# A change to a kernel

A Trainium2 kernel in Tile. Each change is traced through the code before it is run; then its result is given, and at the end why.

## The inputs

From the reference program:

~~~python
D_MODEL = 1024
BATCH = 1
SEQ = 1024
DEPTH = 1
D_MIX = D_MODEL
D_CONV = D_MIX // 2
D_RET = D_MIX - D_CONV
N_RET_HEADS = 4
RET_HEAD_DIM = D_RET // N_RET_HEADS
CONV_WIDTH = 31
CHUNK = 128
D_FF = ((8 * D_MODEL // 3 + 255) // 256) * 256
D_PLE = 256
ROPE_BASE = 10000.0
EPS = 1e-6
D_IN = 2 * D_CONV + 4 * D_RET
kernel_name = "hymba_conformer_retention_block"
_drawn_inputs = setup_inputs
def setup_inputs(seed: int = 0) -> dict:
    key = jax.random.key(seed)
    ks = jax.random.split(key, 20)
    f32 = jnp.float32
    def nrm(k, shape, scale):
        return jax.random.normal(k, shape, f32) * scale
    def gain(k, shape):
        return 1.0 + 0.01 * jax.random.normal(k, shape, f32)
    L = DEPTH
    return {
        "x": nrm(ks[0], (BATCH, SEQ, D_MODEL), 1.0),
        "p": nrm(ks[1], (DEPTH, BATCH, SEQ, D_PLE), 1.0),
        "mix_pre_norm": gain(ks[2], (L, D_MODEL)),
        "w_in": nrm(ks[3], (L, D_MODEL, D_IN), D_MODEL ** -0.5),
        "conv_dw_w": nrm(ks[4], (L, CONV_WIDTH, D_CONV), CONV_WIDTH ** -0.5),
        "conv_dw_b": nrm(ks[5], (L, D_CONV), 0.01),
        "conv_ln_w": gain(ks[6], (L, D_CONV)),
        "conv_ln_b": nrm(ks[7], (L, D_CONV), 0.01),
        "w_out": nrm(ks[8], (L, D_MIX, D_MODEL), D_MIX ** -0.5),
        "mix_post_norm": gain(ks[9], (L, D_MODEL)),
        "ffn_pre_norm": gain(ks[10], (L, D_MODEL)),
        "w_ffn_gate": nrm(ks[11], (L, D_MODEL, D_FF), D_MODEL ** -0.5),
        "w_ffn_up": nrm(ks[12], (L, D_MODEL, D_FF), D_MODEL ** -0.5),
        "w_ffn_down": nrm(ks[13], (L, D_FF, D_MODEL), D_FF ** -0.5),
        "ffn_post_norm": gain(ks[14], (L, D_MODEL)),
        "w_ple_gate": nrm(ks[15], (L, D_MODEL, D_MODEL), D_MODEL ** -0.5),
        "w_ple_proj": nrm(ks[16], (L, D_PLE, D_MODEL), D_PLE ** -0.5),
        "ple_post_norm": gain(ks[17], (L, D_MODEL)),
    }
def setup_inputs(seed=0):
    import zlib
    import numpy as np
    out = dict(_drawn_inputs(seed))
    spreads = {}
    factors = {'mix_pre_norm': 12.188,
     'conv_dw_b': 15.701,
     'conv_ln_w': 36.962,
     'conv_ln_b': 38.432,
     'mix_post_norm': 32.619,
     'ffn_pre_norm': 39.768,
     'ffn_post_norm': 175.449,
     'ple_post_norm': 200.0}
    for name, (base, spread) in spreads.items():
        noise = np.random.default_rng([zlib.crc32(name.encode()), seed]).standard_normal(out[name].shape)
        drawn = base * np.exp(spread * noise) if base else spread * noise
        out[name] = __import__('jax').numpy.asarray(drawn.astype(out[name].dtype))
    for name, factor in factors.items():
        out[name] = (out[name] * factor).astype(out[name].dtype)
    return out
~~~

## The kernel

This version passes the check below.

~~~python
import math
from contextlib import ExitStack
import concourse.bass as bass
import concourse.tile as tile
from concourse import mybir
from concourse._compat import with_exitstack
F32 = mybir.dt.float32
F32R = mybir.dt.float32r
AF = mybir.ActivationFunctionType
ALU = mybir.AluOpType
P = 128
S = 1024
D = 1024
NT = S // P
KC = D // P
HALF = 512
NC = 4
NH = 4
TAPS = 31
DFF = 2816
NM = DFF // P
NH_D = NM // 2
EPS = 1e-6
WARM = 15
GAMMA = [1.0 - 2.0 ** (-5.0 - h) for h in range(NH)]
V_CW = 0
V_CB = NC * TAPS
V_LW = V_CB + NC
V_LB = V_LW + NC
V_MW = V_LB + NC
V_N = V_MW + KC
C_ID = 0
C_TRI = P
C_GP = 2 * P
C_GK = C_GP + NH
C_GQ = C_GK + NH
C_GQ2 = C_GQ + NH
C_MH = C_GQ2 + NH
C_N = C_MH + NT
@with_exitstack
def block_kernel(ctx: ExitStack, tc: tile.TileContext, a, out):
    nc = tc.nc
    const = ctx.enter_context(tc.tile_pool(name="const", bufs=1))
    wp = ctx.enter_context(tc.tile_pool(name="wp", bufs=4))
    io = ctx.enter_context(tc.tile_pool(name="io", bufs=3))
    act = ctx.enter_context(tc.tile_pool(name="act", bufs=9))
    sm = ctx.enter_context(tc.tile_pool(name="sm", bufs=4))
    ps_b = ctx.enter_context(tc.tile_pool(name="ps_b", bufs=4, space=bass.MemoryType.PSUM))
    ps_m = ctx.enter_context(tc.tile_pool(name="ps_m", bufs=4, space=bass.MemoryType.PSUM))
    dram = ctx.enter_context(tc.tile_pool(name="dram", bufs=1, space=bass.MemoryType.DRAM))
    def bank(pool=None):
        pool = pool or ps_m
        nm = "bb" if pool is ps_b else "mb"
        return pool.tile([P, HALF], F32, name=nm, tag=nm)
    def tmp():
        return io.tile([P, HALF], F32, name="tmp", tag="tmp", bufs=3)
    def wb_half(name, c):
        w = io.tile([P, HALF], F32, name="wbh", tag="wbh", bufs=1)
        bcast_row(w, a[name][c * HALF:(c + 1) * HALF])
        return w
    def ring(name):
        return wp.tile([P, S], F32R, name=name, tag="w", bufs=9)
    def small(n=1, name="st", bufs=6):
        return sm.tile([P, n], F32, name=name, tag=f"{name}{n}", bufs=bufs)
    def slot(dt, name):
        return act.tile([P, 4 * S], dt, name=name, tag="act")
    def rows(t):
        return [t[:, i * S:(i + 1) * S] for i in range(4)]
    def halves(t):
        return t.rearrange("p (k x) -> p k x", k=KC)
    def f32(t):
        return t.bitcast(F32)
    cst = const.tile([P, C_N], F32, name="cst")
    vec = const.tile([P, V_N], F32, name="vec")
    junk = const.tile([P, HALF], F32, name="junk")
    ssa = const.tile([P, NT], F32, name="ssa")
    ident = cst[:, C_ID:C_ID + P]
    tri = cst[:, C_TRI:C_TRI + P]
    def split(dst_hi, dst_lo, src, pool_lo=False):
        nc.scalar.copy(out=dst_hi, in_=src)
        eng = nc.gpsimd if pool_lo else nc.vector
        eng.tensor_tensor(out=dst_lo, in0=src, in1=f32(dst_hi), op=ALU.subtract)
    def mm3(ps, sh, sl, mh, ml, first, last, again=False):
        nc.tensor.matmul(ps, lhsT=sh, rhs=mh, start=first, stop=False, skip_group_check=again)
        nc.tensor.matmul(ps, lhsT=sh, rhs=ml, start=False, stop=False, skip_group_check=again)
        nc.tensor.matmul(ps, lhsT=sl, rhs=mh, start=False, stop=last, skip_group_check=again)
    def load_split(src, dst_hi, dst_lo, pool_lo=False, raw=None):
        if raw is None:
            raw = wp.tile(list(src.shape), F32, name="raw", tag="raw", bufs=2)
        nc.sync.dma_start(out=raw, in_=src)
        split(dst_hi, dst_lo, raw, pool_lo)
    order = []
    A_BLOCK = {}
    def add_block(b):
        A_BLOCK[b] = len(order)
        order.append(a["w_in"][b])
    B_, K_, Q_, G_ = 4, 12, 8, 20
    for c in range(2):
        add_block(B_ + c)
        add_block(c)
        if c == 0:
            first_v = len(order)
            order += [a["w_v"][j] for j in range(4)]
    for h in range(NH):
        add_block(K_ + h)
        add_block(Q_ + h)
        if h < 2:
            add_block(B_ + h + 2)
            add_block(h + 2)
        elif h == 2:
            add_block(G_)
    for h in range(1, NH):
        add_block(G_ + h)
    n_pool = len(order)
    first_out = len(order)
    order += [a["w_out"][c, j] for c in range(2) for j in range(4)]
    NPAIR = NM // 2
    first_ple = len(order)
    order += [a["w_ple_gate"][c, j] for c in range(2) for j in range(4)]
    early = slot(F32R, "early")
    units = {}
    made = [0]
    def buffers(i):
        if i < 2:
            r = rows(early)
            return r[2 * i], r[2 * i + 1]
        return [ring("w" + n) for n in "hl"]
    def prepare(upto):
        while made[0] < min(upto, len(order)):
            i = made[0]
            src = order[i]
            with tc.high_priority(offset=400 if i > 5 else 0):
                hi, lo = [b.rearrange("p (k x) -> p k x", k=src.shape[1]) for b in buffers(i)]
                if i > 1:
                    load_split(src, hi, lo)
                else:
                    for k in (slice(0, 4), slice(4, KC)):
                        load_split(src[:, k, :], hi[:, k, :], lo[:, k, :])
            units[i] = hi, lo
            made[0] += 1
    def unit(i):
        prepare(min(i + 4, first_ple) if i < first_ple else i + 4)
        return units[i]
    def rsqrt_mean(ss, n, scale, bias=EPS):
        ms = small(n, "ms")
        nc.gpsimd.tensor_scalar(out=ms, in0=ss, scalar1=scale, scalar2=bias, op0=ALU.mult, op1=ALU.add)
        r = small(n, "rs")
        nc.gpsimd.tensor_tensor(out=r, in0=ms, in1=cst[:, C_MH:C_MH + n], op=ALU.pow)
        return r
    def sumsq(src, dst):
        ss = small(1, "ss")
        nc.scalar.activation(out=dst, in_=src, func=AF.Square, accum_out=ss)
        return ss
    def to_features(src, t, dst):
        c0 = (t % 4) * P
        for g in range(2):
            ps = bank()
            for j in range(4):
                k = 4 * g + j
                nc.tensor.transpose(ps[:, j * P:(j + 1) * P], src[:, k * P:(k + 1) * P], ident)
            split(dst[0][:, 4 * g:4 * g + 4, c0:c0 + P], dst[1][:, 4 * g:4 * g + 4, c0:c0 + P],
                  ps.rearrange("p (k x) -> p k x", k=4))
    def tile_mm(ps, parts, ws, t):
        cs = slice((t % 4) * P, (t % 4 + 1) * P)
        src_hi, src_lo = parts[t // 4]
        for j in range(4):
            hi, lo = ws[j]
            for i in range(2):
                k = 2 * j + i
                mm3(ps, src_hi[:, k, cs], src_lo[:, k, cs], hi[:, i, :], lo[:, i, :], k == 0, k == KC - 1)
    def block_mm(w, src):
        hi, lo = w
        ps = bank(ps_b)
        for k in range(KC):
            mm3(ps, hi[:, k, :], lo[:, k, :], src[0][:, k, :], src[1][:, k, :], k == 0, k == KC - 1)
        return ps
    HS = [slice(0, HALF), slice(HALF, S)]
    def bcast_row(dst, src):
        nc.sync.dma_start(out=dst, in_=src.partition_broadcast(P))
    pT = rows(slot(F32R, "pT"))
    pws = rows(slot(F32R, "pw"))
    pw = [r.rearrange("p (k x) -> p k x", k=2) for r in pws]
    R = [slot(F32R, "R0"), slot(F32R, "R1")]
    A = [slot(F32, f"A{i}") for i in range(3)]
    hs = [(halves(R[0]), halves(R[1]))]
    yc = slot(F32, "yc")
    v = halves(A[0])
    cosT, sinT, *u_rows = rows(A[1])
    kT_, qT_, kd_, sg_ = rows(A[2])
    r8 = const.tile([P, NT], F32, name="r8")
    ones = u_rows[1][:, 0:P]
    nc.gpsimd.memset(ones, 1.0)
    nc.scalar.copy(out=junk[:, 0:1], in_=ones[:, 0:1])
    warm = bank()
    for _ in range(WARM):
        nc.tensor.matmul(warm[:, 0:P], lhsT=ones, rhs=ones, start=True, stop=True)
    xr = rows(yc) + rows(A[0])
    sq = [kT_[:, h_] for h_ in HS]
    sums_ = qT_, sg_
    pe_d = dram.tile([NT, P, D], F32, name="pe_d")
    def pe_tiles(c, ts):
        for t in ts:
            ts_ = slice(t * P, (t + 1) * P)
            pe = bank(ps_b)
            for k in range(2):
                mm3(pe, pT[k][:, ts_], pT[2 + k][:, ts_], pw[c][:, k, :], pw[2 + c][:, k, :], k == 0, k == 1)
            o = tmp()
            nc.scalar.copy(out=o, in_=pe)
            nc.scalar.dma_start(out=pe_d[t][:, HS[c]], in_=o)
    def load_x(hf, ks=range(KC)):
        for k in ks:
            nc.sync.dma_start(out=xr[k][:, HS[hf]], in_=a["xT"][k][:, HS[hf]])
    def squares(hf):
        acc = sums_[0][:, HS[hf]]
        for k in range(KC):
            o = acc if k == 0 else sq[k % 2]
            nc.scalar.activation(out=o, in_=xr[k][:, HS[hf]], func=AF.Square)
            if k:
                nc.vector.tensor_tensor(out=acc, in0=acc, in1=o, op=ALU.add)
    def row_scales(hf):
        ss = bank()
        acc = sums_[0][:, HS[hf]]
        for t in range(4):
            nc.tensor.matmul(ss[:, t:t + 1], lhsT=acc[:, t * P:(t + 1) * P], rhs=ones[:, 0:1], start=True, stop=True)
        ms = small(4, "ms")
        nc.vector.tensor_scalar(out=ms, in0=ss[:, 0:4], scalar1=1.0 / D, scalar2=EPS, op0=ALU.mult, op1=ALU.add)
        r = r8[:, 4 * hf:4 * hf + 4]
        nc.gpsimd.tensor_tensor(out=r, in0=ms, in1=cst[:, C_MH:C_MH + 4], op=ALU.pow)
        diag = kd_[:, HS[hf]]
        for t in range(4):
            nc.vector.tensor_scalar(out=diag[:, t * P:(t + 1) * P], in0=ident, scalar1=r[:, t:t + 1], scalar2=None,
                                    op0=ALU.mult)
        yield
        ps = bank()
        nc.tensor.matmul(ps, lhsT=ones, rhs=diag, start=True, stop=True)
        yield ps
    def normed(hf, rb):
        for k in range(KC):
            x_ = xr[k][:, HS[hf]]
            nc.vector.scalar_tensor_tensor(out=x_, in0=x_, scalar=vec[:, V_MW + k:V_MW + k + 1], in1=rb,
                                           op0=ALU.mult, op1=ALU.mult)
            split(hs[hf][0][:, k, :], hs[hf][1][:, k, :], x_)
    load_split(a["p"][0], pT[0], pT[2])
    load_split(a["w_ple_proj"][0], pw[0], pw[2])
    load_split(a["p"][1], pT[1], pT[3], raw=sg_)
    nc.sync.dma_start(out=cst, in_=a["cst"])
    load_x(0)
    nc.sync.dma_start(out=vec, in_=a["vec"])
    raw = u_rows[0].rearrange("p (k x) -> p k x", k=2)
    nc.sync.dma_start(out=raw, in_=a["w_ple_proj"][1])
    load_x(1)
    pe_tiles(0, range(4))
    squares(0)
    split(pw[1], pw[3], raw)
    pe_tiles(0, range(4, 8))
    scales = row_scales(0)
    next(scales)
    prepare(2)
    pe_tiles(1, range(2))
    rb = next(scales)
    pe_tiles(1, range(2, 8))
    normed(0, rb)
    squares(1)
    prepare(6)
    nc.sync.dma_start(out=cosT, in_=a["cosT"])
    nc.sync.dma_start(out=sinT, in_=a["sinT"])
    R += [slot(F32R, "R2"), slot(F32R, "R3")]
    hs.append((halves(R[2]), halves(R[3])))
    yrow = rows(yc) + [None] * NH
    wv = [unit(first_v + j) for j in range(4)]
    def v_tile(t):
        ps = bank(ps_b)
        tile_mm(ps, hs, wv, t)
        nc.scalar.copy(out=v[:, t, :], in_=ps)
    taps = []
    chains = []
    def step(n=4):
        for _ in range(min(n, len(taps))):
            taps.pop(0)()
        for c in list(chains):
            if next(c, c) is c:
                chains.remove(c)
    def glu(c):
        u = u_rows[c % 2]
        wb_, wa = unit(A_BLOCK[B_ + c]), unit(A_BLOCK[c])
        for hf in range(2):
            if c == 0 and hf == 0:
                acc = [bank(ps_b) for _ in range(2)]
                for k in range(KC):
                    for n, w in enumerate((wb_, wa)):
                        mm3(acc[n], w[0][:, k, :], w[1][:, k, :], hs[0][0][:, k, :], hs[0][1][:, k, :], k == 0, k == KC - 1)
                scales = row_scales(1)
                next(scales)
                b_, a_ = acc
            else:
                b_ = block_mm(wb_, hs[hf])
                a_ = None
            nc.scalar.activation(out=sg_[:, HS[hf]], in_=b_, func=AF.Sigmoid)
            step()
            if a_ is None:
                a_ = block_mm(wa, hs[hf])
            nc.vector.tensor_tensor(out=u[:, HS[hf]], in0=a_, in1=sg_[:, HS[hf]], op=ALU.mult)
            if hf == 0:
                if c == 0:
                    v_tile(0)
                    normed(1, next(scales))
                    v_tile(1)
                step()
        def tap(s):
            j = V_CW + c * TAPS + 30 - s
            if s == 0:
                nc.vector.tensor_scalar(out=yrow[c], in0=u, scalar1=vec[:, j:j + 1],
                                        scalar2=vec[:, V_CB + c:V_CB + c + 1], op0=ALU.mult, op1=ALU.add)
            else:
                nc.vector.scalar_tensor_tensor(out=yrow[c][:, s:], in0=u[:, :S - s], scalar=vec[:, j:j + 1],
                                               in1=yrow[c][:, s:], op0=ALU.mult, op1=ALU.add)
        taps.extend((lambda s=s: tap(s)) for s in range(TAPS))
        step()
    def rotary(b, dst, then=None):
        w = unit(A_BLOCK[b])
        for hf in range(2):
            ps = block_mm(w, hs[hf])
            m1, m2 = tmp(), tmp()
            nc.vector.tensor_tensor(out=m1, in0=ps, in1=cosT[:, HS[hf]], op=ALU.mult)
            nc.vector.tensor_tensor(out=m2[0:64, :], in0=ps[64:128, :], in1=sinT[64:128, HS[hf]], op=ALU.mult)
            nc.vector.tensor_tensor(out=m2[64:128, :], in0=ps[0:64, :], in1=sinT[0:64, HS[hf]], op=ALU.mult)
            nc.vector.tensor_tensor(out=dst[:, HS[hf]], in0=m1, in1=m2, op=ALU.add)
            if hf == 1 and then is not None:
                chains.append(then)
            step(2)
    def retention(h, kT, qT):
        hd = slice(h * P, (h + 1) * P)
        kd = kd_.rearrange("p (c x) -> p c x", c=NT)
        for hf in range(2):
            pt = bank()
            for j in range(4):
                c = 4 * hf + j
                nc.tensor.transpose(pt[:, j * P:(j + 1) * P], kT[:, c * P:(c + 1) * P], ident)
            nc.scalar.activation(out=kd[:, 4 * hf:4 * hf + 4, :], in_=pt.rearrange("p (c x) -> p c x", c=4),
                                 func=AF.Copy, scale=cst[:, C_GK + h:C_GK + h + 1])
        yield
        state = None
        ons = []
        for hf in range(2):
            st_ps = bank()
            kv_ps = bank()
            for j in range(4):
                c = 4 * hf + j
                cs = slice(c * P, (c + 1) * P)
                js = slice(j * P, (j + 1) * P)
                nc.tensor.matmul(st_ps[:, js], lhsT=kT[:, cs], rhs=qT[:, cs], start=True, stop=True)
                if c < NT - 1:
                    nc.tensor.matmul(kv_ps[:, js], lhsT=kd[:, c, :], rhs=v[:, c, hd], start=True, stop=True)
            yield
            o_ps = bank()
            ss = small(4, "so")
            for j in range(4):
                c = 4 * hf + j
                cs = slice(c * P, (c + 1) * P)
                js = slice(j * P, (j + 1) * P)
                pT = sm.tile([P, P], F32, name="pT", tag="pT", bufs=2)
                nc.vector.scalar_tensor_tensor(out=pT, in0=st_ps[:, js], scalar=cst[:, C_GP + h:C_GP + h + 1],
                                               in1=tri, op0=ALU.mult, op1=ALU.mult)
                nc.tensor.matmul(o_ps[:, js], lhsT=pT, rhs=v[:, c, hd], start=True, stop=c == 0)
                if c > 0:
                    nc.tensor.matmul(o_ps[:, js], lhsT=qT[:, cs], rhs=state, start=False, stop=True)
                if c < NT - 1:
                    new = sm.tile([P, P], F32, name="state", tag="state", bufs=2)
                    if c == 0:
                        nc.vector.tensor_copy(out=new, in_=kv_ps[:, js])
                    else:
                        nc.vector.scalar_tensor_tensor(out=new, in0=state, scalar=float(GAMMA[h] ** P),
                                                       in1=kv_ps[:, js], op0=ALU.mult, op1=ALU.add)
                    state = new
                nc.scalar.activation(out=junk[:, js], in_=o_ps[:, js], func=AF.Square, accum_out=ss[:, j:j + 1])
            ms = small(4, "ms")
            nc.gpsimd.tensor_scalar(out=ms, in0=ss, scalar1=cst[:, C_GQ2 + h:C_GQ2 + h + 1], scalar2=EPS,
                                    op0=ALU.mult, op1=ALU.add)
            r = small(4, "rs")
            nc.gpsimd.tensor_tensor(out=r, in0=ms, in1=cst[:, C_MH:C_MH + 4], op=ALU.pow)
            r2 = small(4, "r2")
            nc.gpsimd.tensor_scalar(out=r2, in0=r, scalar1=cst[:, C_GQ + h:C_GQ + h + 1], scalar2=None, op0=ALU.mult)
            on = tmp()
            for j in range(4):
                js = slice(j * P, (j + 1) * P)
                nc.scalar.activation(out=on[:, js], in_=o_ps[:, js], func=AF.Copy, scale=r2[:, j:j + 1])
            ons.append(on)
            yield
        for hf in range(2):
            pt = bank()
            for j in range(4):
                js = slice(j * P, (j + 1) * P)
                nc.tensor.transpose(pt[:, js], ons[hf][:, js], ident)
            nc.scalar.copy(out=yrow[NC + h][:, HS[hf]], in_=pt)
            yield
    def conv_norm():
        nt = u_rows + [cosT, sinT]
        for t in range(NT):
            ps = bank()
            for c in range(NC):
                nc.tensor.transpose(ps[:, c * P:(c + 1) * P], yrow[c][:, t * P:(t + 1) * P], ident)
            bs = small(6, "bs")
            nc.vector.bn_stats(out=bs, in_=ps)
            mv = small(2, "mv")
            nc.vector.bn_aggr(out=mv, in_=bs)
            r = rsqrt_mean(mv[:, 1:2], 1, 1.0)
            nc.vector.tensor_scalar(out=nt[t // 2][:, HS[t % 2]], in0=ps, scalar1=mv[:, 0:1], scalar2=r,
                                    op0=ALU.subtract, op1=ALU.mult)
            if t in (1, 3, 5):
                yield
        for hf in range(2):
            for c in range(NC):
                ps = bank()
                for t in range(4 * hf, 4 * hf + 4):
                    o = (t % 2) * HALF + c * P
                    nc.tensor.transpose(ps[:, (t % 4) * P:(t % 4 + 1) * P], nt[t // 2][:, o:o + P], ident)
                nc.scalar.activation(out=yrow[c][:, HS[hf]], in_=ps, func=AF.Silu, scale=vec[:, V_LW + c:V_LW + c + 1],
                                     bias=vec[:, V_LB + c:V_LB + c + 1])
            yield
    def gate(h, hf, late=False):
        s_ = tmp()
        nc.scalar.activation(out=s_, in_=block_mm(unit(A_BLOCK[G_ + h]), hs[hf]), func=AF.Silu)
        step()
        yh = yrow[NC + h][:, HS[hf]]
        def mult():
            nc.vector.tensor_tensor(out=yh, in0=yh, in1=s_, op=ALU.mult)
        if late:
            return mult
        mult()
    def y_split(hf):
        hi, lo = hs[hf]
        for k in list(range(NC, KC)) + list(range(NC)):
            split(hi[:, k, :], lo[:, k, :], yrow[k][:, HS[hf]])
    glu(0)
    yh = slot(F32, "yh")
    yrow[NC:] = rows(yh)
    for t in range(2, NT):
        v_tile(t)
        step()
    glu(1)
    for h in range(NH):
        kT = kT_ if h < 3 else sg_
        rotary(K_ + h, kT)
        rotary(Q_ + h, qT_, retention(h, kT, qT_))
        if h < 2:
            glu(h + 2)
        elif h == 2:
            for hf in range(2):
                gate(0, hf)
    step(len(taps))
    chains.append(conv_norm())
    gate(1, 0)
    gate(2, 0)
    mult = gate(3, 0, late=True)
    gate(1, 1)
    gate(2, 1)
    mult()
    y_split(0)
    gate(3, 1)
    assert not chains and not taps
    y_split(1)
    x1_d = dram.tile([S, D], F32, name="x1_d")
    f_d = dram.tile([NM, P, S], F32, name="f_d")
    y0 = halves(A[0])
    x_rows = rows(A[1])
    *hn_rows, wb2 = rows(A[2])
    bcast_row(wb2, a["ffn_pre"])
    def half0(t, ps, dst, wb):
        nc.gpsimd.tensor_scalar(out=ssa[:, t:t + 1], in0=sumsq(ps, junk), scalar1=1.0 / D, scalar2=EPS,
                                op0=ALU.mult, op1=ALU.add)
        nc.vector.tensor_tensor(out=dst, in0=ps, in1=wb, op=ALU.mult)
    def half1(t, ps, y_, wb, x, out=None):
        ss = sumsq(ps, junk)
        d = tmp()
        nc.vector.tensor_tensor(out=d, in0=ps, in1=wb, op=ALU.mult)
        r = rsqrt_mean(ss, 1, 1.0 / D, ssa[:, t:t + 1])
        for c, s_ in enumerate((y_, d)):
            nc.vector.scalar_tensor_tensor(out=x[:, HS[c]], in0=s_, scalar=r, in1=x[:, HS[c]],
                                           op0=ALU.mult, op1=ALU.add)
            if out is not None:
                nc.sync.dma_start(out=out[:, HS[c]], in_=x[:, HS[c]])
    Q = [slice(i * HALF, (i + 1) * HALF) for i in range(4)]
    def chunks(t):
        return t.rearrange("p (k x) -> p k x", k=4)
    def load_group(g, raw):
        nc.sync.dma_start(out=raw, in_=(a["w_gate"], a["w_up"])[g % 2][g // 2])
        return raw
    def sums(raw):
        b11, b21, b22, b12 = (raw[:, q] for q in Q)
        be, ga = (wp.tile([P, S], F32, name=n, tag="raw", bufs=2) for n in ("tb", "tg"))
        t1, t2 = ga[:, Q[0]], be[:, Q[0]]
        for o, x, y in ((t1, b12, b11), (t2, b22, t1), (be[:, Q[1]], b22, b12), (ga[:, Q[1]], t2, b21)):
            nc.vector.tensor_tensor(out=o, in0=x, in1=y, op=ALU.subtract)
        return be, ga
    def halves_of(t, hi=None):
        hi, lo = ring("hi") if hi is None else hi, ring("lo")
        split(hi, lo, t)
        return hi, lo
    def delta(raw):
        de = ring("de")
        split(de[:, Q[0]], de[:, Q[1]], raw[:, Q[2]])
        return de
    def parts(al, be, ga, de):
        pair = lambda t, q: tuple(chunks(h_[:, Q[q]]) for h_ in t)
        return {"B11": pair(al, 0), "B21": pair(al, 1), "T2": pair(be, 0), "T3": pair(be, 1),
                "T1": pair(ga, 0), "T4": pair(ga, 1), "B22": (chunks(de[:, Q[0]]), chunks(de[:, Q[1]]))}
    def group(g):
        with tc.high_priority(offset=100 if g > 3 else 0):
            raw = load_group(g, work[0][:, (g % 2) * 4 * HALF:(g % 2 + 1) * 4 * HALF])
            be, ga = sums(raw)
            return parts(halves_of(raw[:, 0:S]), halves_of(be), halves_of(ga), delta(raw))
    wb = wb_half("mix_post", 0)
    w = [unit(first_out + j) for j in range(4)]
    for t in range(NT):
        ps = bank(ps_b)
        tile_mm(ps, hs, w, t)
        half0(t, ps, y0[:, t, :], wb)
    HR = [slot(F32, "HR0"), slot(F32, "HR1")]
    hr = [[chunks(h_[:, k * 4 * HALF:(k + 1) * 4 * HALF]) for k in range(2)] for h_ in HR]
    def to_raw(src, t):
        c0 = (t % 4) * P
        for k in range(2):
            ps = bank()
            for j in range(4):
                c = 4 * k + j
                nc.tensor.transpose(ps[:, j * P:(j + 1) * P], src[:, c * P:(c + 1) * P], ident)
            nc.scalar.copy(out=hr[t // 4][k][:, :, c0:c0 + P], in_=ps.rearrange("p (k x) -> p k x", k=4))
    comb = {}
    def room(n):
        s_ = slot(F32R, n)
        comb[n] = tuple(chunks(s_[:, i * 4 * HALF:(i + 1) * 4 * HALF]) for i in range(2))
        return comb[n]
    late = []
    wb = wb_half("mix_post", 1)
    w = [unit(first_out + 4 + j) for j in range(4)]
    for t in range(NT):
        ps = bank(ps_b)
        tile_mm(ps, hs, w, t)
        x1, hn = x_rows[t % 2], hn_rows[t % 3]
        nc.sync.dma_start(out=x1, in_=a["x"][t * P:(t + 1) * P, :])
        half1(t, ps, y0[:, t, :], wb, x1)
        nc.sync.dma_start(out=x1_d[t * P:(t + 1) * P, :], in_=x1)
        r = rsqrt_mean(sumsq(x1, hn), 1, 1.0 / D)
        nc.vector.scalar_tensor_tensor(out=hn, in0=x1, scalar=r, in1=wb2, op0=ALU.mult, op1=ALU.mult)
        late.append((hn, t))
        if t > 1:
            to_raw(*late.pop(0))
        if t == 2:
            raws = [load_group(0, A[1][:, 2 * S:4 * S])]
            alpha = halves_of(raws[0][:, 0:S], wp.tile([P, S], F32R, name="aux", tag="auxh", bufs=1))
            sums0 = sums(raws[0])
        if t == 5:
            for k, n in enumerate(("A11", "A12")):
                split(*room(n), hr[0][k])
            raws.append(load_group(1, A[0][:, 0:2 * S]))
    while late:
        to_raw(*late.pop(0))
    (a11, a12), (a21, a22) = hr
    for n in ("S2", "S3", "S1", "A22", "S4"):
        room(n)
    alpha1 = halves_of(raws[1][:, 0:S])
    KS = (slice(0, 2), slice(2, 4))
    def part(n, src, ks):
        split(comb[n][0][:, ks, :], comb[n][1][:, ks, :], src[:, ks, :])
    def both(o, x, y, op, ks, eng=nc.vector):
        eng.tensor_tensor(out=o[:, ks, :], in0=x[:, ks, :], in1=y[:, ks, :], op=op)
    beta0 = halves_of(sums0[0])
    for ks in KS:
        part("A22", a22, ks)
        both(a22, a21, a22, ALU.add, ks)
        both(a21, a11, a21, ALU.subtract, ks)
        both(a11, a22, a11, ALU.subtract, ks)
        part("S2", a11, ks)
    gamma0 = halves_of(sums0[1])
    sums1 = sums(raws[1])
    beta1 = halves_of(sums1[0])
    for ks in KS:
        part("S3", a21, ks)
    for ks in KS:
        part("S1", a22, ks)
    for ks in KS:
        both(a12, a12, a11, ALU.subtract, ks, nc.gpsimd)
    for ks in KS:
        part("S4", a12, ks)
    gamma1 = halves_of(sums1[1])
    ready = [parts(*g) for g in ((alpha, beta0, gamma0, delta(raws[0])), (alpha1, beta1, gamma1, delta(raws[1])))]
    fx = []
    turn = [0]
    def row():
        if turn[0] < 3:
            turn[0] += 1
            return tmp()
        if not fx:
            r_ = slot(F32, "fx")
            fx.extend(r_[:, i * HALF:(i + 1) * HALF] for i in range(8))
        turn[0] += 1
        return fx[(turn[0] - 4) % 8]
    def product(ps, w, x, first):
        (wh_, wl_), (xh, xl) = w, x
        for k in range(4):
            mm3(ps, wh_[:, k, :], wl_[:, k, :], xh[:, k, :], xl[:, k, :], first and k == 0, k == 3, again=not first)
    def strassen(w, x, sink, early=False):
        X = bank(ps_b)
        product(X, w["B11"], x["A11"], True)
        c1 = row()
        nc.scalar.copy(out=c1, in_=X)
        yield
        def second():
            product(X, w["B21"], x["A12"], False)
            sink(0, 0, X, None)
        if early:
            second()
            yield
        Y = bank(ps_b)
        product(Y, w["T2"], x["S2"], True)
        u2 = row()
        nc.vector.tensor_tensor(out=u2, in0=Y, in1=c1, op=ALU.add)
        yield
        if not early:
            second()
            yield
        product(Y, w["T3"], x["S3"], False)
        nc.vector.tensor_tensor(out=c1, in0=Y, in1=c1, op=ALU.add)
        yield
        Z = bank()
        product(Z, w["T1"], x["S1"], True)
        c22 = row()
        nc.vector.tensor_tensor(out=c22, in0=Z, in1=c1, op=ALU.add)
        sink(1, 1, c22, c22)
        yield
        W = bank()
        product(W, w["T4"], x["A22"], True)
        nc.vector.tensor_tensor(out=c1, in0=c1, in1=W, op=ALU.subtract)
        sink(1, 0, c1, c1)
        yield
        product(Z, w["B22"], x["S4"], False)
        nc.vector.tensor_tensor(out=u2, in0=u2, in1=Z, op=ALU.add)
        sink(0, 1, u2, u2)
        yield
    def gate_sink(s_):
        def sink(i, j, y, own):
            s_[i, j] = row() if own is None else own
            nc.scalar.activation(out=s_[i, j], in_=y, func=AF.Silu)
        return sink
    def up_sink(m, s_):
        def sink(i, j, y, own):
            o = s_[i, j] if own is None else own
            nc.vector.tensor_tensor(out=o, in0=y, in1=s_[i, j], op=ALU.mult)
            nc.sync.dma_start(out=f_d[2 * m + j][:, HS[i]], in_=o)
        return sink
    def run(*gens):
        gens = list(gens)
        while gens:
            gens = [g for g in gens if next(g, g) is not g]
    t_d = dram.tile([4, P, NH_D, HALF], F32, name="t_d")
    def down_sums(k):
        wd = a["w_down"]
        pin = tc.keep_in_program_order
        sub = lambda o, x, y: pin(nc.vector.tensor_tensor(out=o, in0=x, in1=y, op=ALU.subtract))
        b11, b12, b22 = tmp(), tmp(), tmp()
        for o, n in ((b11, 0), (b12, 3), (b22, 2)):
            pin(nc.sync.dma_start(out=o, in_=wd[n][:, k, :]))
        yield
        sub(b11, b12, b11)
        sub(b12, b22, b12)
        sub(b22, b22, b11)
        for o, n in ((b11, 0), (b12, 2), (b22, 1)):
            nc.sync.dma_start(out=t_d[n][:, k, :], in_=o)
        yield
        b21 = tmp()
        pin(nc.sync.dma_start(out=b21, in_=wd[1][:, k, :]))
        yield
        sub(b21, b22, b21)
        nc.sync.dma_start(out=t_d[3][:, k, :], in_=b21)
    NPAIR = NM // 2
    sums_d = (None for k in range(NH_D) for _ in down_sums(k))
    work = []
    for m in range(NPAIR):
        s_ = {}
        if m == 0:
            g0, g1 = ready.pop(0), ready.pop(0)
            pair = [strassen(g0, comb, gate_sink(s_), True), strassen(g1, comb, up_sink(m, s_), True)]
            for _ in range(4):
                for g in pair:
                    next(g)
            work.append(slot(F32, "work"))
            ready.append(group(2))
            run(*pair)
        else:
            for i in range(2):
                g0 = ready.pop(0)
                if 2 * m + i + 1 < 2 * NPAIR:
                    ready.append(group(2 * m + i + 1))
                n_ = 0
                for _ in strassen(g0, comb, (up_sink(m, s_) if i else gate_sink(s_))):
                    n_ += 1
                    if m > 1 and n_ in (2, 5):
                        next(sums_d, None)
    CH = [(k, min(k + 2, NH_D)) for k in range(0, NH_D, 2)]
    wr = slot(F32, "wr")
    fq = [slot(F32, f"fq{i}") for i in range(6)]
    def rows_of(q, k0, k1):
        r_ = 10 * q + k0 if k0 < 10 else 40 + q
        return fq[r_ // 8][:, (r_ % 8) * HALF:(r_ % 8 + k1 - k0) * HALF]
    Q11, Q22, Q21, Q12 = range(4)
    wbd = wp.tile([P, S], F32, name="wbd", tag="auxh", bufs=1)
    yb = [slot(F32, "yb0"), slot(F32, "yb1")]
    ybuf = [[y_[:, (4 * g + t) * HALF:(4 * g + t + 1) * HALF] for t in range(4)] for y_ in yb for g in range(2)]
    u3, c22, c11, u2 = ybuf
    def chunk_rows(t, n):
        return t.rearrange("p (k x) -> p k x", k=n)
    def load_f(q, i, kh, k0, k1):
        nc.sync.dma_start(out=chunk_rows(rows_of(q, k0, k1), k1 - k0),
                          in_=f_d[kh * NH_D + k0:kh * NH_D + k1, :, HS[i]].rearrange("k p x -> p k x"))
    def raw_w(n, k0, k1):
        return wr[:, (n % 4) * S:(n % 4) * S + (k1 - k0) * HALF]
    def load_w(n, src, k0, k1):
        nc.sync.dma_start(out=chunk_rows(raw_w(n, k0, k1), k1 - k0), in_=src[:, k0:k1, :])
    def pair_of(src, n):
        if n == 1:
            b = ring("s1")
            hi, lo = b[:, Q[0]], b[:, Q[1]]
        else:
            hi, lo = ring("sh"), ring("sl")
        split(hi, lo, src)
        return [t.rearrange("p (k x) -> p k x", k=n) for t in (hi, lo)]
    def vsum(o, x, y, op=ALU.add):
        nc.vector.tensor_tensor(out=o, in0=x, in1=y, op=op)
    def sums23(k0, k1):
        a11, s3, s2 = (rows_of(q, k0, k1) for q in (Q11, Q21, Q22))
        vsum(s3, a11, s3, ALU.subtract)
        vsum(s2, s2, s3, ALU.subtract)
    def sums14(k0, k1):
        s1, s4, s2 = (rows_of(q, k0, k1) for q in (Q11, Q12, Q22))
        vsum(s1, s1, s2)
        vsum(s4, s4, s2, ALU.subtract)
    wd = a["w_down"]
    SEVEN = [(Q11, wd[0], None, [(Q11, 0, 0)]), (Q12, wd[1], None, [(Q12, 0, 1), (Q21, 1, 0), (Q22, 1, 1)]),
             (Q22, t_d[1], sums23, []), (Q21, t_d[2], None, []), (Q11, t_d[0], sums14, [(Q21, 1, 1)]),
             (Q21, t_d[3], None, []), (Q12, wd[2], None, [])]
    steps = [(p, g) for p in range(7) for g in range(len(CH))]
    prepared = []
    done = [0, 0]
    def ahead(n):
        while len(prepared) < n and done[0] < len(steps):
            with tc.high_priority(offset=120):
                while done[1] < min(done[0] + 4, len(steps)):
                    p, g = steps[done[1]]
                    for f_ in SEVEN[p][3]:
                        load_f(*f_, *CH[g])
                    load_w(done[1], SEVEN[p][1], *CH[g])
                    done[1] += 1
                p, g = steps[done[0]]
                q, _, sums_, _ = SEVEN[p]
                if sums_ is not None:
                    sums_(*CH[g])
                n_ = CH[g][1] - CH[g][0]
                prepared.append((pair_of(rows_of(q, *CH[g]), n_), pair_of(raw_w(done[0], *CH[g]), n_)))
                done[0] += 1
    def mms(acc, t, ops, start, end, again):
        (sh, sl), (th, tl) = ops
        n = sh.shape[1]
        for i in range(n):
            cs = slice(t * P, (t + 1) * P)
            mm3(acc[t], sh[:, i, cs], sl[:, i, cs], th[:, i, :], tl[:, i, :], start and i == 0, end and i == n - 1, again)
    def product_d(acc, first, each=None, tail=0):
        n = len(CH)
        for g in range(n - tail):
            ahead(2)
            ops = prepared.pop(0)
            for t in range(4):
                mms(acc, t, ops, first and g == 0, g == n - 1, not first)
            if each is not None:
                each(g)
        if tail:
            ahead(tail)
            last = [prepared.pop(0) for _ in range(tail)]
            for t in range(4):
                for g, ops in enumerate(last):
                    mms(acc, t, ops, False, g == tail - 1, not first)
                yield t
    def run_d(*args, **kw):
        for _ in product_d(*args, **kw):
            pass
    def banks(pool):
        return [bank(pool) for _ in range(4)]
    def part0(t, y, dst, wb):
        half0(t, y, dst, wb)
    def part1(t, y, first_, wb, x, c):
        ss = sumsq(y, junk)
        d = tmp()
        nc.vector.tensor_tensor(out=d, in0=y, in1=wb, op=ALU.mult)
        r = rsqrt_mean(ss, 1, 1.0 / D, ssa[:, t:t + 1])
        for h_, s_ in ((1 - c, first_), (c, d)):
            nc.vector.scalar_tensor_tensor(out=x[:, HS[h_]], in0=s_, scalar=r, in1=x[:, HS[h_]],
                                           op0=ALU.mult, op1=ALU.add)
    ahead(2)
    bcast_row(wbd, a["ffn_post"])
    X = banks(ps_b)
    run_d(X, True)
    for t in range(4):
        nc.scalar.copy(out=u3[t], in_=X[t])
    Y = banks(ps_m)
    run_d(Y, True)
    for t in range(4):
        vsum(c11[t], Y[t], u3[t])
        half0(t, c11[t], c11[t], wbd[:, HS[0]])
    X = banks(ps_b)
    run_d(X, True)
    for t in range(4):
        vsum(u2[t], X[t], u3[t])
    Y = banks(ps_m)
    run_d(Y, True)
    for t in range(4):
        vsum(u3[t], Y[t], u2[t])
    Z = banks(ps_b)
    run_d(Z, True)
    for t in range(4):
        vsum(c22[t], Z[t], u3[t])
        half0(4 + t, c22[t], c22[t], wbd[:, HS[1]])
    x2 = rows(slot(F32, "x2a")) + rows(slot(F32, "x2b"))
    for t in (4, 5, 6, 7, 0, 1, 2, 3):
        nc.sync.dma_start(out=x2[t], in_=x1_d[t * P:(t + 1) * P, :])
    W = banks(ps_m)
    run_d(W, True)
    x2T = [None, (halves(slot(F32R, "x2T1h")), halves(slot(F32R, "x2T1l")))]
    for t in range(4):
        vsum(u3[t], u3[t], W[t], ALU.subtract)
        part1(4 + t, u3[t], c22[t], wbd[:, HS[0]], x2[4 + t], 0)
    def each(g):
        if 0 < g < 5:
            to_features(x2[3 + g], 3 + g, x2T[1])
    late = []
    for t in product_d(Z, False, each, 1):
        if t == 0:
            to_features(x2[7], 7, x2T[1])
            x2T[0] = halves(slot(F32R, "x2T0h")), halves(slot(F32R, "x2T0l"))
            pe_s = [slot(F32, "pe0"), slot(F32, "pe1")]
            pe = [r.rearrange("p (t x) -> p t x", t=4) for r in pe_s]
            for n in (1, 0):
                nc.sync.dma_start(out=pe[n], in_=pe_d[4 * n:4 * n + 4].rearrange("t p x -> p t x"))
        vsum(u2[t], Z[t], u2[t])
        part1(t, u2[t], c11[t], wbd[:, HS[1]], x2[t], 1)
        late.append((x2[t], t, x2T[0]))
    e0 = halves(slot(F32, "e0"))
    for c in range(2):
        wb = wb_half("ple_post", c)
        w = [unit(first_ple + 4 * c + j) for j in range(4)]
        for t in (4, 5, 6, 7, 0, 1, 2, 3):
            ps = bank(ps_b)
            tile_mm(ps, x2T, w, t)
            if late:
                to_features(*late.pop(0))
            sg = tmp()
            nc.scalar.activation(out=sg, in_=ps, func=AF.Sigmoid)
            nc.vector.tensor_tensor(out=sg, in0=pe[t // 4][:, t % 4, HS[c]], in1=sg, op=ALU.mult)
            if c == 0:
                half0(t, sg, e0[:, t, :], wb)
            else:
                half1(t, sg, e0[:, t, :], wb, x2[t], out[t * P:(t + 1) * P, :])
def _constants():
    import numpy as np
    half = 64
    ex = (-np.arange(half, dtype=np.float32) / np.float32(half)).astype(np.float64)
    fr = np.power(10000.0, ex).astype(np.float32)
    ang = (np.arange(S, dtype=np.float32)[:, None] * fr[None, :]).astype(np.float64).T
    cos, sin = np.cos(ang), np.sin(ang)
    cosT = np.concatenate([cos, cos], 0).astype(np.float32)
    sinT = np.concatenate([sin, -sin], 0).astype(np.float32)
    c = np.zeros((P, C_N), np.float64)
    c[:, C_ID:C_ID + P] = np.eye(P)
    j = np.arange(P)
    c[:, C_TRI:C_TRI + P] = (j[:, None] <= j[None, :])
    scale = P ** -0.5
    for h in range(NH):
        lg = math.log(GAMMA[h])
        c[:, C_GP + h] = scale * np.exp(-lg * (j + 1))
        c[:, C_GK + h] = scale * np.exp(lg * (P - 1 - j))
        c[:, C_GQ + h] = np.exp(lg * (j + 1))
        c[:, C_GQ2 + h] = np.exp(2 * lg * (j + 1)) / P
    c[:, C_MH:C_MH + NT] = -0.5
    return c.astype(np.float32), cosT, sinT
def _layout(i):
    import numpy as np
    g = {k: np.asarray(v) for k, v in i.items()}
    def cols(w, n):
        k, m = w.shape
        return np.ascontiguousarray(w.reshape(k // P, P, m // n, n).transpose(2, 1, 0, 3))
    def pairs(w, n=2):
        k = w.shape[0]
        return np.ascontiguousarray(w.reshape(k // 256, 2, P, n, HALF).transpose(3, 0, 2, 1, 4))
    def quarters(w):
        n = w.shape[1] // 256
        b = w.reshape(2, 4, P, n, 2, P).transpose(3, 0, 4, 2, 1, 5)
        return np.ascontiguousarray(np.stack([b[:, 0, 0], b[:, 1, 0], b[:, 1, 1], b[:, 0, 1]], 2).reshape(n, P, 4 * HALF))
    def rows4(w):
        b = w.reshape(2, NH_D, P, 2, HALF).transpose(0, 3, 2, 1, 4)
        return np.ascontiguousarray(np.stack([b[0, 0], b[1, 0], b[1, 1], b[0, 1]]))
    def chan(v):
        return v.reshape(NC, P).T
    cw = g["conv_dw_w"][0].T.reshape(NC, P, TAPS).transpose(1, 0, 2).reshape(P, NC * TAPS)
    vec = np.concatenate([cw, chan(g["conv_dw_b"][0]), chan(g["conv_ln_w"][0]), chan(g["conv_ln_b"][0]),
                          g["mix_pre_norm"][0].reshape(KC, P).T], 1)
    cst, cosT, sinT = _constants()
    return {
        "x": g["x"][0], "xT": g["x"][0].T.reshape(KC, P, S), "p": np.ascontiguousarray(g["p"][0, 0].T.reshape(2, P, S)), "w_in": cols(g["w_in"][0], P), "w_v": pairs(np.ascontiguousarray(g["w_in"][0][:, 2048:2560]), 1)[0],
        "vec": np.ascontiguousarray(vec),
        "w_out": pairs(g["w_out"][0]), "w_gate": quarters(g["w_ffn_gate"][0]), "w_up": quarters(g["w_ffn_up"][0]),
        "w_down": rows4(g["w_ffn_down"][0]), "w_ple_gate": pairs(g["w_ple_gate"][0]),
        "w_ple_proj": pairs(g["w_ple_proj"][0])[:, 0], "mix_post": g["mix_post_norm"][0],
        "ffn_pre": g["ffn_pre_norm"][0], "ffn_post": g["ffn_post_norm"][0], "ple_post": g["ple_post_norm"][0],
        "cst": cst, "cosT": cosT, "sinT": sinT,
    }
def kernel(**inputs):
    import numpy as np
    import concourse.bacc as bacc
    from concourse.bass_utils import run_bass_kernel_spmd
    nc = bacc.Bacc("TRN2", target_bir_lowering=False, num_devices=1)
    arrays, aps = {}, {}
    for name, v in _layout(inputs).items():
        v = np.ascontiguousarray(v)
        arrays[f"in_{name}"] = v
        aps[name] = nc.dram_tensor(f"in_{name}", v.shape, mybir.dt.from_np(v.dtype), kind="ExternalInput").ap()
    out = nc.dram_tensor("out_0", (S, D), F32, kind="ExternalOutput").ap()
    with tile.TileContext(nc) as tc:
        block_kernel(tc, aps, out)
    r = run_bass_kernel_spmd(nc, [arrays], core_ids=[0])
    return r.results[0]["out_0"].reshape(1, S, D)
~~~

## The check

Each version is built for the chip and then run in the instruction-level simulator with its race detector on. The run must end, and the outputs must be finite and agree with the reference within bounds. A version can fail by a data race, a semaphore race, a deadlock, NaN or inf, wrong values, a read of memory that it has not written, or a refusal by the build. The simulator fills memory that was never written with NaN and refuses most reads of bytes that still belong to an earlier tile. Tile gives a tile its slot at its first write; tiles of one tag take their slots in the order in which the code first writes them, while other ready work may be reordered; a deadlock over slots is found when the kernel is built.

## Change 1, to the kernel above

~~~diff
--- before.py
+++ after.py
@@ -463,7 +463,7 @@
     f_d = dram.tile([NM, P, S], F32, name="f_d")
     y0 = halves(A[0])
     x_rows = rows(A[1])
-    *hn_rows, wb2 = rows(A[2])
+    wb2 = wp.tile([P, S], F32, name="wb2", tag="auxh", bufs=1)
     bcast_row(wb2, a["ffn_pre"])
     def half0(t, ps, dst, wb):
         nc.gpsimd.tensor_scalar(out=ssa[:, t:t + 1], in0=sumsq(ps, junk), scalar1=1.0 / D, scalar2=EPS,
@@ -492,8 +492,9 @@
         for o, x, y in ((t1, b12, b11), (t2, b22, t1), (be[:, Q[1]], b22, b12), (ga[:, Q[1]], t2, b21)):
             nc.vector.tensor_tensor(out=o, in0=x, in1=y, op=ALU.subtract)
         return be, ga
-    def halves_of(t, hi=None):
-        hi, lo = ring("hi") if hi is None else hi, ring("lo")
+    def halves_of(t, hi=None, lo=None):
+        if hi is None:
+            hi, lo = ring("hi"), ring("lo")
         split(hi, lo, t)
         return hi, lo
     def delta(raw):
@@ -509,81 +510,75 @@
             raw = load_group(g, work[0][:, (g % 2) * 4 * HALF:(g % 2 + 1) * 4 * HALF])
             be, ga = sums(raw)
             return parts(halves_of(raw[:, 0:S]), halves_of(be), halves_of(ga), delta(raw))
+    al = rows(slot(F32R, "al"))
     wb = wb_half("mix_post", 0)
     w = [unit(first_out + j) for j in range(4)]
     for t in range(NT):
         ps = bank(ps_b)
         tile_mm(ps, hs, w, t)
         half0(t, ps, y0[:, t, :], wb)
-    HR = [slot(F32, "HR0"), slot(F32, "HR1")]
-    hr = [[chunks(h_[:, k * 4 * HALF:(k + 1) * 4 * HALF]) for k in range(2)] for h_ in HR]
-    def to_raw(src, t):
-        c0 = (t % 4) * P
-        for k in range(2):
-            ps = bank()
-            for j in range(4):
-                c = 4 * k + j
-                nc.tensor.transpose(ps[:, j * P:(j + 1) * P], src[:, c * P:(c + 1) * P], ident)
-            nc.scalar.copy(out=hr[t // 4][k][:, :, c0:c0 + P], in_=ps.rearrange("p (k x) -> p k x", k=4))
+        if t == 2:
+            raws = [load_group(0, A[1][:, 2 * S:4 * S])]
+            alpha0 = halves_of(raws[0][:, 0:S], al[0], al[1])
+            sums0 = sums(raws[0])
     comb = {}
     def room(n):
         s_ = slot(F32R, n)
         comb[n] = tuple(chunks(s_[:, i * 4 * HALF:(i + 1) * 4 * HALF]) for i in range(2))
-        return comb[n]
-    late = []
+    def place(n, src, i):
+        ps = bank()
+        for j in range(4):
+            nc.tensor.transpose(ps[:, j * P:(j + 1) * P], src[:, j * P:(j + 1) * P], ident)
+        cs = slice(i * P, (i + 1) * P)
+        split(comb[n][0][:, :, cs], comb[n][1][:, :, cs], ps.rearrange("p (k x) -> p k x", k=4))
+    H = [rows(slot(F32, "H0")), rows(slot(F32, "H1"))]
+    SRC = {n: {} for n in ("A11", "A12", "A22", "S1", "S2", "S3", "S4")}
+    def pair_sums(i):
+        (a11, a12), (a21, a22) = ([r[:, h_] for h_ in HS] for r in (H[0][i], H[1][i]))
+        s1 = y0[:, 4 + i, :]
+        for n, o, x, y, op in (("S1", s1, a21, a22, ALU.add), ("S3", a21, a11, a21, ALU.subtract),
+                               ("S2", a11, s1, a11, ALU.subtract), ("S4", a12, a12, a11, ALU.subtract)):
+            nc.vector.tensor_tensor(out=o, in0=x, in1=y, op=op)
+            SRC[n][i] = o
+        SRC["A22"][i] = a22
     wb = wb_half("mix_post", 1)
     w = [unit(first_out + 4 + j) for j in range(4)]
     for t in range(NT):
         ps = bank(ps_b)
         tile_mm(ps, hs, w, t)
-        x1, hn = x_rows[t % 2], hn_rows[t % 3]
+        x1, hn = x_rows[t % 2], H[t // 4][t % 4]
         nc.sync.dma_start(out=x1, in_=a["x"][t * P:(t + 1) * P, :])
         half1(t, ps, y0[:, t, :], wb, x1)
         nc.sync.dma_start(out=x1_d[t * P:(t + 1) * P, :], in_=x1)
         r = rsqrt_mean(sumsq(x1, hn), 1, 1.0 / D)
         nc.vector.scalar_tensor_tensor(out=hn, in0=x1, scalar=r, in1=wb2, op0=ALU.mult, op1=ALU.mult)
-        late.append((hn, t))
-        if t > 1:
-            to_raw(*late.pop(0))
-        if t == 2:
-            raws = [load_group(0, A[1][:, 2 * S:4 * S])]
-            alpha = halves_of(raws[0][:, 0:S], wp.tile([P, S], F32R, name="aux", tag="auxh", bufs=1))
-            sums0 = sums(raws[0])
+        if t == 4:
+            for n in ("A11", "A12"):
+                room(n)
+        if t >= 4:
+            for c, n in enumerate(("A11", "A12")):
+                place(n, H[0][t - 4][:, HS[c]], t - 4)
+            pair_sums(t - 4)
         if t == 5:
-            for k, n in enumerate(("A11", "A12")):
-                split(*room(n), hr[0][k])
             raws.append(load_group(1, A[0][:, 0:2 * S]))
-    while late:
-        to_raw(*late.pop(0))
-    (a11, a12), (a21, a22) = hr
-    for n in ("S2", "S3", "S1", "A22", "S4"):
+            alpha1 = halves_of(raws[1][:, 0:S], al[2], al[3])
+    def combine(n):
         room(n)
-    alpha1 = halves_of(raws[1][:, 0:S])
-    KS = (slice(0, 2), slice(2, 4))
-    def part(n, src, ks):
-        split(comb[n][0][:, ks, :], comb[n][1][:, ks, :], src[:, ks, :])
-    def both(o, x, y, op, ks, eng=nc.vector):
-        eng.tensor_tensor(out=o[:, ks, :], in0=x[:, ks, :], in1=y[:, ks, :], op=op)
+        for i in range(4):
+            place(n, SRC[n][i], i)
     beta0 = halves_of(sums0[0])
-    for ks in KS:
-        part("A22", a22, ks)
-        both(a22, a21, a22, ALU.add, ks)
-        both(a21, a11, a21, ALU.subtract, ks)
-        both(a11, a22, a11, ALU.subtract, ks)
-        part("S2", a11, ks)
+    combine("S2")
     gamma0 = halves_of(sums0[1])
     sums1 = sums(raws[1])
     beta1 = halves_of(sums1[0])
-    for ks in KS:
-        part("S3", a21, ks)
-    for ks in KS:
-        part("S1", a22, ks)
-    for ks in KS:
-        both(a12, a12, a11, ALU.subtract, ks, nc.gpsimd)
-    for ks in KS:
-        part("S4", a12, ks)
+    combine("S3")
+    delta0 = delta(raws[0])
     gamma1 = halves_of(sums1[1])
-    ready = [parts(*g) for g in ((alpha, beta0, gamma0, delta(raws[0])), (alpha1, beta1, gamma1, delta(raws[1])))]
+    combine("S1")
+    combine("A22")
+    delta1 = delta(raws[1])
+    combine("S4")
+    ready = [parts(alpha0, beta0, gamma0, delta0), parts(alpha1, beta1, gamma1, delta1)]
     fx = []
     turn = [0]
     def row():
~~~

### Trace

1. The diff, hunk by hunk.
 - `wb2` leaves row 3 of `A[2]` for a `[P, S]` tile of tag "auxh" (one slot). `hn_rows` disappears.
 - `halves_of` takes an optional `lo` besides `hi`.
 - A new `al = rows(slot(F32R, "al"))` of tag "act" (9 slots of 16 KiB).
 - In the first w_out loop, at `t == 2`, group 0 is loaded into `A[1][:, 2 * S:4 * S]`. `alpha0` is split into `al[0], al[1]`, and `sums0 = sums(raws[0])` takes two tiles of tag "raw" (2 slots). Previously this stood in the second loop.
 - `HR0/HR1` and `to_raw` become `H0/H1`, which hold normalized rows. `pair_sums` combines rows before transposing, and `place` transposes through `bank()` and splits into `comb`.
 - After the loop, `combine` replaces `part`/`both`. `delta0` and `delta1` move among the "w" ring tiles.

2. Is `wb2` written before it is read, and does its tag collide? `bcast_row(wb2, a["ffn_pre"])` writes all of it, and the `hn` instruction of the second loop reads it. The next "auxh" tile is `wbd`, first written at `bcast_row(wbd, a["ffn_post"])`, long after the last read of `wb2`. The old `aux` tile is gone, so one slot of unchanged 4 KiB serves. No other tag grows. Closed.

3. Who else uses the bytes of the early group load? `A[1]` rows 2 and 3 are `u_rows`, which serve as `nt[0]` and `nt[1]` in `conv_norm`. The last transposes of them precede `y_split` in the code, and they are accesses of the same tile, so the load is ordered after them. `x_rows[t % 2]` uses rows 0 and 1 only. Disjoint, closed.

4. "act" slots. Held when the w_out loops begin: R0..R3, A0, A1, and A2, yc, yh, which drain. `al`, `H0`, `H1` take those three: 9 held. At `t == 4`, A11 and A12 need R0 and R1, whose last readers are the `t = 3` matmuls (`parts[t // 4]`). S2 and S3 take R2 and R3 after `t = 7`. S1, A22 and S4 need releases of `al` (after the early B11/B21 products, which need only A11, A12 and the alphas), of A1 (after `delta0`), and of H1 (after `combine("A22")`) or A0. None of those releases waits on the tile that it serves. This order can be satisfied.

5. Data of `pair_sums`, trip i = 0: a11, a12 are halves of `H[0][0]`; a21, a22 of `H[1][0]`, written at t = 4 just before. `s1 = y0[:, 4, :]` was last read by `half1` at t = 4. S1 = a21+a22, S3 = a11−a21, S2 = s1−a11, S4 = a12−S2: the same formulas as before. A11 and A12 are placed before a11 and a12 are overwritten. The last trip, i = 3 at t = 7, matches. `load_group(1, A[0][:, 0:2 * S])` at t = 5 covers `y0` rows 0..3, already consumed; S1 rows 4..7 lie beyond. `place` writes four 128-column transposes into a full bank, and VectorE's subtract has one PSUM input, the other being SBUF. Legal.

6. The "raw" tag around the moved `sums`. Which w_out units are prepared before `t == 2` of the first loop? `unit(i)` runs `prepare(min(i + 4, first_ple) ...)`, and `first_ple = first_out + 8`. The first list ends with `unit(first_out + 3)`, so upto = first_out + 7. The loop `while made[0] < min(upto, len(order))` then stops after index first_out + 6. Index first_out + 7 is not yet prepared. Earlier units reach no further: `unit(first_out - 1)` gives upto first_out + 3.

7. At `t == 2`, `sums(raws[0])` creates `tb` and `tg`, both of `tag="raw", bufs=2`. Both slots are then occupied. Their last readers are `beta0 = halves_of(sums0[0])` and `gamma0 = halves_of(sums0[1])`, both after the second loop.

8. Next in code: `w = [unit(first_out + 4 + j) ...]`. Its first call has upto first_out + 8 and prepares index first_out + 7. `buffers` gives two tiles of the ring "w" and `load_split` creates a "raw" tile, since `raw is None`. This is the third "raw" tile after `tb` and `tg`, so `nc.sync.dma_start(out=raw, in_=src)` waits for `tb` to be released.

9. Can `tb` be released first? That needs the split of `beta0`, which writes `ring("hi"), ring("lo")`. Those are "w" tiles created after the ring tiles of unit first_out + 7. Tiles of one tag are first written in code order, so `beta0` rings come after unit first_out + 7's rings. Those are first written by `split(dst_hi, dst_lo, raw, ...)`, which needs the raw load of step 8. The cycle is closed: raw load → release of `tb` → `beta0` split → turn in the "w" ring → unit first_out + 7's split → raw load.

10. Could `tc.high_priority(offset=400)` in `prepare` lift unit first_out + 7's load ahead of `tb` and `tg`? It changes which ready work goes first, but not the code order of first writes within "raw". `tb` and `tg` are written first, and their inputs (group 0's load) wait on nothing later. The priority does not break the cycle.

11. Is there a second dependence, independent of ring order? The second loop's `tile_mm` needs `ws[3]`, that very unit, to finish any output tile. So the `hn` tiles, H and every comb operand wait for it too. In the old text `sums0` stood in the second loop, after all eight w_out units were prepared, so no "raw" tile of `prepare` stood between `tb` and its reader. The early move removed that.

12. Remaining "w" order: beta0 2, gamma0 2, beta1 2, de0 1, gamma1 2 = 9, and de1 the tenth, which needs `beta0` freed after T2·S2 and T3·S3. Those operands come earlier than `delta1`, so that part has no cycle of its own.

13. Weighing: data, PSUM and space checks close. The slot cycle of steps 6 to 9 depends on no timing and should appear at build, before any value exists. The forecast is a deadlock over the "raw" and "w" slots.

Verdict before the run: it deadlocks (chance of passing: 6 in 100).

### Result

The version deadlocked.

~~~text
DeadlockException: Deadlock detected!
Tile wbd_6441 (needed by I-6470, InstDMACopy from kernel.py::179) is waiting for a slot of tag 'auxh' of pool 'wp' (bufs=1); all of that tag's slots are held by wb2_2730.
Tile wbh_8040 (needed by I-8041, InstDMACopy from kernel.py::179) is waiting for a slot of tag 'wbh' (without tag= or offset=, a tile's tag is its name) of pool 'io' (bufs=1); all of that tag's slots are held by wbh_3002.
Tile raw_3006 (needed by I-3007, InstDMACopy from kernel.py::90) is waiting for a slot of tag 'raw' (without tag= or offset=, a tile's tag is its name) of pool 'wp' (bufs=2); all of that tag's slots are held by tb_2849, tg_2850.
Tile bb_3186 (needed by I-3187, InstMatmult from kernel.py::84) is waiting for a slot of tag 'bb' (without tag= or offset=, a tile's tag is its name) of pool 'ps_b' (bufs=4); all of that tag's slots are held by bb_3010, bb_3054, bb_3098, bb_3142.
If the tiles on a line above must be live at the same time, raise bufs= for their tag or give some of them another tag.
  line 920, in kernel: with tile.TileContext(nc) as tc:
~~~

## Trying a fix

Steps 6 to 9 found this fault. `raw_3006`, at line 90, is the load of unit `first_out + 7`; `tb_2849` and `tg_2850` hold both "raw" slots, and `bb_3186` is a symptom. The repair must create the sums after that unit's "raw" tile.

~~~diff
--- before.py
+++ after.py
@@ -521,5 +521,4 @@
             raws = [load_group(0, A[1][:, 2 * S:4 * S])]
             alpha0 = halves_of(raws[0][:, 0:S], al[0], al[1])
-            sums0 = sums(raws[0])
     comb = {}
     def room(n):
@@ -544,4 +543,5 @@
     wb = wb_half("mix_post", 1)
     w = [unit(first_out + 4 + j) for j in range(4)]
+    sums0 = sums(raws[0])
     for t in range(NT):
         ps = bank(ps_b)
~~~

All eight w_out units now own their "raw" turns before `tb` and `tg`, so the splits free both slots. The early load and `alpha0` stay. The hidden risk is space later: S1 and A22 can take `al` and `A[1]`, S4 takes `H1`, `fx` takes `H0`, and `de1` waits only for products on S2 and S3. No cycle was found there, so a pass is likely. Chance of passing: 86 in 100.

The patched version passed the check.

The run confirms that the order of "raw" tiles was the fault and that no later slot cycle remains; the patched version was not run on a chip. The patch cures the fault for the check. It gives up forming `sums0` inside the first w_out loop, while the early load and `alpha0` stay. The forecast's "`de1` waits only for products on S2 and S3" is false: T3·S3 also waits for `u2`, whose row is in `fx`. Nor must every repair create the sums after that unit's "raw" tile: a further slot for "raw", or a tag of their own for `tb` and `tg`, would break this cycle too where SBUF has the room.

## Why change 1 failed

The deciding rule, that tiles of one tag are first written in code order, is part of the check; the slot counts come from the code. The order cannot be satisfied when all slots of a tag are held by tiles each of which needs, for its release, a turn on a second tag behind work that still needs a slot of the first.

The original kernel was protected by its placement: `sums0` stood at `t == 2` of the second loop, after all eight w_out units had been prepared.

On a chip. The build stops while the instructions are being ordered, so no program exists and nothing reaches a chip.

The trace in hindsight. The forecast was right, and steps 6 to 9 decided it: the count up to first_out + 6, the third "raw" tile, and the "w" order that closes the cycle. The "w" sum in step 12, recounted, is 2+2+2+1+2 = 9, with `de1` tenth. The patched version keeps `al`, `H0`, `H1`, `place`, `combine` and the moved `wb2` and passes, so the doubts of steps 2 to 5 and 12 about slots, overlaps and values close for the check. Step 4 is wrong, though, that no release waits on the tile that it serves: `A0` cannot serve S4, because its release needs `delta1`, which waits through `beta0`, T3·S3 and `u2` for `fx`, and `fx` takes its slot after S4. S4 can take `H1`, so the order can still be satisfied. Step 12 leaves out the same wait for `fx`, so its reason is incomplete, although its conclusion holds.

To carry over. When a computation is moved earlier, list the tiles it takes from a shared tag and every later request on that tag before its readers run, including those made inside a look-ahead helper such as `prepare`. If the readers must also take turns behind that helper on another tag, the two tags can form a cycle.
